# A change to a kernel

A Trainium2 kernel in raw Bass. Each change is traced through the code before it is run; then its result is given, and at the end why.

## The inputs

From the reference program:

~~~python
D_MODEL = 2048
BATCH = 1
SEQ = 256
DEPTH = 1
GRID_W = 64
N_META = 16
EPS = 1e-6
NEG_INF = -1e30
NA_HEADS = 8
NA_HEAD_DIM = 128
NA_WIN_ROWS = 8
NA_WIN_COLS = 16
NA_COL_BLOCK = 16
NA_KEY_COLS = NA_COL_BLOCK + NA_WIN_COLS
MLA_HEADS = 8
MLA_Q_RANK = 512
MLA_KV_RANK = 256
MLA_NOPE_DIM = 128
MLA_ROPE_DIM = 64
MLA_V_DIM = 128
MLA_QK_DIM = MLA_NOPE_DIM + MLA_ROPE_DIM
ROPE_THETA = 10000.0
Q_BLOCK = 128
D_FF = 5632
CONV_W = 3
NA_WIDTH = NA_HEADS * NA_HEAD_DIM
MLA_WIDTH = MLA_HEADS * MLA_V_DIM
D_MIX = NA_WIDTH + MLA_WIDTH
IN_COLS = 3 * NA_WIDTH + MLA_Q_RANK + MLA_KV_RANK + MLA_ROPE_DIM
IN_SPLITS = [NA_WIDTH, 2 * NA_WIDTH, 3 * NA_WIDTH, 3 * NA_WIDTH + MLA_Q_RANK, 3 * NA_WIDTH + MLA_Q_RANK + MLA_KV_RANK]
CONV_WIDTH = 3
CONV_GROUPS = 8
D_CONV = D_MODEL // 2
HGRN_HEADS = 8
HGRN_DK = 128
HGRN_DV = (D_MODEL // 2) // HGRN_HEADS
D_HGRN_K = HGRN_HEADS * HGRN_DK
D_HGRN_V = HGRN_HEADS * HGRN_DV
CHUNK = 64
N_MOD = 6
D_IN = sum(SPLITS)
def setup_inputs(seed=0):
    out = dict(first_inputs(seed))
    for name, value in second_inputs(seed + 1).items():
        if name != "x":
            out[name + "_2"] = value
    return out
def setup_inputs(seed=0):
    import zlib
    import numpy as np
    out = dict(_drawn_inputs(seed))
    spreads = {}
    factors = {'conv_b': 8.0,
     'b_ada_2': 3.462,
     'norm_mix_g_2': 8.0,
     'lb_param_2': 39.951,
     'gnorm_g_2': 200.0,
     'norm_ffn_g_2': 64.0,
     'norm_final_g_2': 21.337}
    for name, (base, spread) in spreads.items():
        noise = np.random.default_rng([zlib.crc32(name.encode()), seed]).standard_normal(out[name].shape)
        drawn = base * np.exp(spread * noise) if base else spread * noise
        out[name] = __import__('jax').numpy.asarray(drawn.astype(out[name].dtype))
    for name, factor in factors.items():
        out[name] = (out[name] * factor).astype(out[name].dtype)
    return out
~~~

## The kernel

This version passes the check below. Parts that the changes do not touch are left out, as marked.

~~~python
from contextlib import ExitStack
import numpy as np
import concourse.bass as bass
from concourse import mybir
F32 = mybir.dt.float32
F32R = mybir.dt.float32r
ALU = mybir.AluOpType
ACT = mybir.ActivationFunctionType
AX = mybir.AxisListType
P = 128
D = 2048
KD = D // P
# ... lines 13 to 53 left out
        rot[i, 32 + i] = 1.0
    put("rot", rot)
    inv = np.float32(10000.0) ** (-np.arange(0, 64, 2, dtype=np.float32) / np.float32(64))
    ang = np.arange(T, dtype=np.float32)[None, :] * inv[:, None]
    put("cos", np.concatenate([np.cos(ang), np.cos(ang)], 0).astype(np.float32))
    put("sin", np.concatenate([np.sin(ang), np.sin(ang)], 0).astype(np.float32))
    qc = np.arange(P) % GRID
    start = np.clip(qc - WIN // 2, 0, GRID - WIN)
    kc = np.arange(SEQ) % GRID
    ok = (kc[None, :] >= start[:, None]) & (kc[None, :] < start[:, None] + WIN)
    put("namask", np.where(ok, 0.0, NEG).astype(np.float32))
    put("eps", np.full((P, 1), EPS, np.float32))
    return out
def level_masks():
    s = np.arange(P)[:, None]
    t = np.arange(P)[None, :]
    masks = [(s == t)]
    for m in LEVELS:
        masks.append((s // (2 * m) == t // (2 * m)) & ((s // m) % 2 == 0) & ((t // m) % 2 == 1))
# ... lines 73 to 78 stand in the diff
NGC = 3
X0, XQ, XKV, XB, XHID, XOC, XOH = "x", "q", "kv", "b", "hid", "oc", "oh"
PAIR = [(0, 128), (128, 128)]
Q0 = META - 2
QT = [(META, P), (META + P, P), (Q0, META - Q0)]
KT = [(META, P), (META + P, P), (0, META)]
class Gemm:
    def __init__(self, operand, t0, t1, tiles, banks):
        self.operand, self.t0, self.t1, self.tiles, self.banks = operand, t0, t1, tiles, banks
        self.slabs, self.use, self.done = [], [], 0
def make_plan():
    slabs, gemms, order = [], {}, []
    uses = [0] * 4
    parity = [0]
    def add(key, w, k0, nk, c0, ncols, operand, t0, t1, tiles=PAIR, banks=None):
        if banks is None:
            banks = ([0, 1], [2, 3])[parity[0]]
            parity[0] ^= 1
        banks = banks[:len(tiles)]
# ... lines 98 to 109 left out
    for g in range(2):
        add(("cq", g), "w_in", 0, 16, 3072 + 256 * g, 256, X0, Q0, T)
    add(("ckv", 0), "w_in", 0, 16, 3584, 256, X0, 0, T)
    add(("kpe", 0), "w_in", 0, 16, 3840, 64, X0, 0, T, [(0, 64)])
# ... lines 114 to 156 left out
    def start(self, name, gen, slow=False, front=False):
        self.named[name] = gen
        self.pumps[gen] = 0
        queue = self.slow if slow else self.quick
        queue.insert(0 if front else len(queue), gen)
# ... lines 162 to 191 left out
def pause(n):
    for _ in range(n):
        yield
# ... lines 195 to 210 left out
N_IN, N_CQ, N_CKV, N_B, N_A, N_FFN1, N_MIX2, N_FFN2 = range(8)
PAIR_BASE = {N_IN: 0, N_CQ: 8, N_CKV: 10}
# ... lines 213 to 220 left out
def build(nc, A, out):
    ctx = ExitStack()
    with ctx:
# ... lines 224 to 263 left out
        kpe = sb("kpe", [64, T])
        kpe2 = sb("kpe2", [64, T])
        shared = cursor[0]
        cq = sb("cq", [P, 4, T])
        ckv = sb("ckv", [P, 2, T])
# ... lines 269 to 333 left out
        def norm_src(n, i):
            if n == N_CQ:
                return cq[:, i, Q0:T]
            if n == N_CKV:
                return ckv[:, i, :]
# ... lines 339 to 361 left out
        def last_use(key, j):
            g = GEMMS[key]
            return s_bank[g.banks[j]], g.use[j]
# ... lines 365 to 452 left out
        def tensor_program(pe):
            lanes = Lanes()
            ada_done = [0]
            def gemm(key, ready=None, hold=False):
                g = GEMMS[key]
                x = OPERAND[g.operand]
                n = g.t1 - g.t0
                for j, b in enumerate(g.banks):
                    if g.use[j] > 1:
                        pe.wait_ge(s_bank[b], g.use[j] - 1)
                for i in g.slabs:
                    _, _, k0, nk, _, ncols = SLABS[i]
                    last = i == g.slabs[-1]
                    h = wh[i % NS][:, 0:nk * ncols].rearrange("p (c n) -> p c n", c=nk)
                    l = wl[i % NS][:, 0:nk * ncols].rearrange("p (c n) -> p c n", c=nk)
                    for c in range(nk):
                        k = k0 + c
                        if c == 0:
                            pe.wait_ge(s_lo, 2 * i + 1)
                        if c == nk // 2:
                            pe.wait_ge(s_lo, 2 * i + 2)
                        if ready is not None:
                            ready(k)
                        end = last and c == nk - 1
                        for j, (o, w) in enumerate(g.tiles):
                            dst = ps[g.banks[j]][0:w, 0:n]
                            pe.matmul(dst, h[:, c, o:o + w], x[:, 0, k, g.t0:g.t1], start=(k == 0), stop=False)
                            pe.matmul(dst, h[:, c, o:o + w], x[:, 1, k, g.t0:g.t1], start=False, stop=False)
                            m = pe.matmul(dst, l[:, c, o:o + w], x[:, 0, k, g.t0:g.t1], start=False, stop=end)
                            if c == nk - 1 and j == len(g.tiles) - 1:
                                m.then_inc(s_slab, 1)
                        if c in ticks(nk) and not (hold and last):
                            lanes.pump(c == nk - 1 or c == nk // 2 - 1)
# ... lines 486 to 520 left out
                pairs = NORM_CHUNKS[n] // 2
                bufs = pair_bufs(n)
                m = T - NORM_T0[n]
                if n:
                    pe.wait_ge(s_rs, n)
                for i in range(pairs):
                    pe.wait_ge(s_pd, PAIR_BASE[n] + i + 1)
                    pe.matmul(PX[2][:, 0:m], ones, bufs[i % len(bufs)][0][:, 0:m], start=(i == 0), stop=(i == pairs - 1)).then_inc(s_pp, 1)
            def square_sums(n):
                m = T - (NORM_T0[n] if n < 8 else 16)
                who = "b" if n == N_B else "a"
                count, bufs, bank = SQ_COUNT[n], sq_bufs(n), PX[2]
                pe.wait_ge(s_rs, n)
                if n == N_B:
                    pe.wait_ge(s_sq[who], SQ_ACT[n] + count - 1)
                pe.wait_ge(s_sp[who], SQ_POOL[n] + count - 3)
                pe.matmul(bank[:, 0:m], ones, sq_acc(n)[:, 0:m], start=True, stop=False)
                pe.wait_ge(s_sq[who], SQ_ACT[n] + count - 1)
                pe.matmul(bank[:, 0:m], ones, bufs[(count - 3) % len(bufs)][:, 0:m], start=False, stop=False)
# ... lines 540 to 549 stand in the diff
                yield from pause(2)
                pe.wait_ge(s_kr, 1)
                pe.matmul(PX[1][0:64, 0:T], C("rot", 64, 64), kpe[:, :], start=True, stop=True).then_inc(s_krp, 1)
            def finish(n, *after):
                while lanes.running(*after):
                    yield
                yield from pause(2)
                square_sums(n)
                yield
# ... lines 559 to 565 stand in the diff
                    if k == 15:
                        pe.wait_ge(s_acc, i + 1)
                        if g:
                            pe.wait_ge(s_mod, g)
                        for j in range(4):
                            m = pe.transpose(PX[3][:, 128 * j:128 * j + 128], ada_acc[:, 128 * j:128 * j + 128], ident)
                        m.then_inc(s_apm, 1)
                        yield
                        ada_done[0] = g + 1
            def mod_until(g):
                while ada_done[0] < g:
                    lanes.pump()
            def rstds(lane):
                bank, k2, q2 = PX[lane], lane_r[lane], lane_p[lane]
                pe.matmul(bank[:, 0:T], ones, k2[:, :], start=True, stop=True)
                for j, (t, _) in enumerate(QT):
                    m = pe.matmul(bank[:, 400 + j:401 + j], q2[:, t:t + P], ones[:, 0:1], start=True, stop=True)
                m.then_inc(s_lpe[lane], 1)
            def attend(lane, ACT_EV, DVE_EV, n, v, qk, keys_of):
# ... lines 585 to 637 left out
                yield from attend(lane, MLA_ACT, MLA_DVE, n, v, [(q, k), (qr, kr)], lambda j: T)
            def na(j, p):
                lane, n = j, p
                q, k, v = sets_of(2 * p + j, j)
                yield from pause(PAUSES[4])
                if n == 0:
                    pe.wait_ge(s_kr, 4)
                pe.wait_ge(s_lact[lane], event(NA_ACT, "a3", n))
                rstds(lane)
                yield MORE
                yield MORE
                yield MORE
                yield from pause(PAUSES[5])
                pe.wait_ge(s_lact[lane], event(NA_ACT, "sq", n))
                yield from attend(lane, NA_ACT, NA_DVE, n, v, [(q, k)], keys_na)
            pe.wait_ge(s_cst, 16)
            pair_sums(N_IN)
            x_in = normed(N_IN)
# ... lines 656 to 663 stand in the diff
                if o[0] == "m":
                    lanes.drain("latent", "key_rope")
                    gemm_by_head(("qup", p), normed(N_CQ) if p == 0 else None)
                    lanes.reach(LAST_SCORES, "mla0", "mla1")
                    gemm_by_head(("kvup", p), normed(N_CKV) if p == 0 else None)
                    lanes.drain("mla0", "mla1")
                    lanes.start("mla1", mla(1, p), front=True)
                    lanes.start("mla0", mla(0, p), front=True)
                    if p == 3:
                        lanes.start("fin_b", finish(N_B, "mla0", "mla1"))
                    continue
                n = "qkv".index(o[0])
                gemm(("na", p, n))
                if o[0] == "v":
                    lanes.drain("na0", "na1")
                    lanes.start("na1", na(1, p), front=True)
                    lanes.start("na0", na(0, p), front=True)
            lanes.start("fin_a", finish(N_A, "na0", "na1"))
# ... lines 682 to 702 left out
            def hgrn(p):
# ... lines 704 to 707 left out
                for j in range(2):
                    pe.wait_ge(*last_use(("i", p), j))
# ... lines 710 to 718 left out
                for lv in range(8):
                    bank = (bA, bB)[lv % 2]
                    q, k = (hq, hk) if lv == 0 else (hQs[lv % 2], hKs[lv % 2])
                    if lv == 0:
                        for j in range(2):
                            pe.wait_ge(*last_use(("q", p), j))
# ... lines 725 to 792 left out
        def gpsimd_program(pool):
            lanes = Lanes()
            ada_done = [0]
            def gemm(key, hold=False):
                for i in GEMMS[key].slabs:
                    nk = SLABS[i][3]
                    last = i == GEMMS[key].slabs[-1]
                    for c in sorted(ticks(nk)):
                        if not (hold and last):
                            lanes.pump(c == nk - 1 or c == nk // 2 - 1)
            def norm_lows(n):
                t0 = NORM_T0[n]
                m = T - t0
                bufs = nx_bufs(n)
                for i in range(1, NORM_CHUNKS[n], 2):
                    if NORM_SHIFT[n]:
                        pool.wait_ge(s_ny, NORM_Y[n] + i // 2 + 1)
                    else:
                        pool.wait_ge(s_nh, NORM_X[n] + i + 1)
                    pool.tensor_tensor(NORM_DST[n][:, 1, i, t0:T], bufs[i % len(bufs)][:, 0:m],
                                       NORM_DST[n][:, 0, i, t0:T].bitcast(F32), ALU.subtract).then_inc(s_nlp, 1)
                    if i % 4 == 3:
                        yield
            def squares(n, i):
                who = "b" if n == N_B else "a"
                count, bufs = SQ_COUNT[n], sq_bufs(n)
                m = T - (NORM_T0[n] if n < 8 else 16)
                if 1 <= i < count - 2:
                    pool.wait_ge(s_sq[who], SQ_ACT[n] + i + 1)
                    if i > 1:
                        pool.wait_ge(s_sp[who], SQ_POOL[n] + i - 1)
# ... lines 824 to 833 stand in the diff
                    yield
                yield from pause(2)
                yield
                yield from norm_lows(n)
            def attend():
                yield MORE
                yield from pause(PAUSES[0])
                for j in range(3):
                    for _ in range(5):
                        yield MORE
                    yield from pause(PAUSES[1] if j < 2 else PAUSES[2])
                    yield MORE
                    yield from pause(PAUSES[3])
                    yield MORE
                    yield MORE
            def mla(j, p):
                lane, n = 2 + j, p
                q2, k2 = lane_p[lane][0:64, Q0:T], lane_r[lane][0:64, :]
                pool.wait_ge(s_lact[lane], event(MLA_ACT, "a2", n))
# ... lines 853 to 862 left out
            def na(j, p):
                pool.wait_ge(s_bias[j], 96 * (p + 1))
                pool.tensor_tensor(na_bias[j][:, :, META:T], na_bias[j][:, :, META:T],
                                   C("namask", 256).unsqueeze(1).to_broadcast([P, 2, 256]), ALU.add).then_inc(s_nab[j], 1)
                yield from pause(PAUSES[4])
                for _ in range(3):
                    yield MORE
                yield from pause(PAUSES[5])
                yield from attend()
                squares(N_A, 2 * p + j)
            def ada():
                w = A["w_ada_2"].rearrange("(c p) n -> p c n", p=P)
                def fetch(i):
                    g, k = divmod(i, 16)
                    if i >= NADA:
                        pool.wait_ge(s_acc, i - NADA + 1)
                    pool.dma_start(ada_raw[i % NADA][:, :], w[:, k, 512 * g:512 * g + 512]).then_inc(s_ada[i % NADA], 16)
                for lane in range(4):
# ... lines 881 to 887 stand in the diff
                        fetch(i + AHEAD)
                    yield
                    if k == 15:
                        yield
                        ada_done[0] = g + 1
            def mod_until(g):
                while ada_done[0] < g:
                    lanes.pump()
            pool.memset(small[:, 251:252], 1.0).then_inc(s_one, 1)
            for h in range(HEADS):
# ... lines 898 to 906 stand in the diff
                if o[0] == "m":
                    lanes.drain("latent")
                    gemm(("qup", p))
                    lanes.reach(LAST_SCORES, "mla0", "mla1")
                    gemm(("kvup", p))
                    lanes.drain("mla0", "mla1")
                    lanes.start("mla1", mla(1, p), front=True)
                    lanes.start("mla0", mla(0, p), front=True)
                    if p == 3:
                        lanes.start("fin_b", finish(N_B, "mla0", "mla1"))
                    continue
                gemm(("na", p, "qkv".index(o[0])))
                if o[0] == "v":
                    lanes.drain("na0", "na1")
                    lanes.start("na1", na(1, p), front=True)
                    lanes.start("na0", na(0, p), front=True)
            lanes.start("fin_a", finish(N_A, "na0", "na1"))
            lanes.drain("fin_b")
# ... lines 925 to 984 left out
            for q in range(4):
                x = H[:, 4 * q + 1, 16:T]
                pool.wait_ge(s_rr, 9)
                pool.wait_ge(*last_use((2, "down", 1, 2 * q), 1))
                pool.tensor_tensor(x, x, rstd[:, 0:SEQ], ALU.mult).then_inc(s_fp, 1)
        def scalar_program(act):
# ... lines 991 to 1003 left out
            def gemm(key, hold=False):
                for i in GEMMS[key].slabs:
                    nk = SLABS[i][3]
                    held = hold and i == GEMMS[key].slabs[-1]
                    split(2 * (i + 1) if held else 2 * (i + 2) + 1)
                    for c in range(nk):
                        if held:
                            continue
                        if c in ticks(nk):
                            lanes.pump(c == nk - 1 or c == nk // 2 - 1)
                        if c == nk // 2 - 1:
                            split(2 * (i + 3))
# ... lines 1016 to 1022 left out
                    evicted = 1
                for c in range(nk):
                    if c == nk - 1:
                        if not lanes.reached(LAST_SCORES, *held):
                            lanes.pump()
                            lanes.reach(LAST_SCORES, *held)
                            c = nk
                        for head in range(evicted, 2):
                            evict(head)
                    if c < nk and c in ticks(nk):
                        lanes.pump(c == nk - 1 or c == nk // 2 - 1)
                    if c == nk // 2 - 1:
                        split(2 * (i + 3))
                lanes.reach(LAST_SCORES, *held)
            def ready_sqrt():
                act.activation(small[:, 250:251], small[:, 251:252], ACT.Sqrt)
            def pair_squares(n):
                bufs = pair_bufs(n)
                m = T - NORM_T0[n]
# ... lines 1042 to 1047 stand in the diff
            def root(n):
                m = T - (NORM_T0[n] if n < 8 else 16)
                if n in PAIR_BASE:
                    act.wait_ge(s_pp, PAIR_BASE[n] + NORM_CHUNKS[n] // 2)
                else:
                    act.wait_ge(s_ss, SQ_ORDER.index(n) + 1)
                if n:
                    act.wait_ge(s_nx, NORM_X[n])
                act.activation(rstd[:, 0:m], PX[2][:, 0:m], ACT.Sqrt, bias=eps, scale=1.0 / (NORM_D[n] if n < 8 else D)).then_inc(s_rs, 1)
            def norm_his(n, slab_done):
                t0 = NORM_T0[n]
                m = T - t0
                count = NORM_CHUNKS[n]
                if slab_done:
                    act.wait_ge(s_slab, slab_done)
                def shifted(i):
                    if NORM_SHIFT[n] and i % 2:
                        x = nx_bufs(n)[i % len(nx_bufs(n))][:, 0:m]
                        act.activation(x, x, ACT.Identity, bias=norm_shift(n, i)).then_inc(s_ny, 1)
# ... lines 1067 to 1076 left out
                    else:
                        act.activation(h, x, ACT.Copy).then_inc(s_nh, 1)
                    if i >= 2:
                        shifted(i - 2)
                    if i == 11 and n > N_A:
                        split(halves[0] + 2)
                    if i % 4 == 3:
                        yield
                shifted(count - 2)
                shifted(count - 1)
            def squares(n, i, src, source_sem, value):
                who = "b" if n == N_B else "a"
                count, bufs = SQ_COUNT[n], sq_bufs(n)
                m = T - (NORM_T0[n] if n < 8 else 16)
                act.wait_ge(source_sem, value)
                if i == 0:
                    act.activation(sq_acc(n)[:, 0:m], src, ACT.Square).then_inc(s_sq[who], 1)
                else:
                    if i > len(bufs):
# ... lines 1096 to 1107 stand in the diff
            def finish(n, slab_done, *after):
                while lanes.running(*after):
                    yield
                yield from pause(2)
                root(n)
                yield
                yield from norm_his(n, slab_done)
            def evac(key, j, w, dst, part=0):
                if part:
                    act.wait_ge(s_part, part)
                else:
                    act.wait_ge(s_slab, done(key))
                s, use = last_use(key, j)
                act.activation(dst, ps[GEMMS[key].banks[j]][0:w, 0:GEMMS[key].t1 - GEMMS[key].t0], ACT.Copy).then_inc(s, 1)
            def attend(lane, PE_EV, DVE_EV, n, dst, keys_of):
                bank, pb, ptb, pt2, vt, cc = PX[lane], lane_p[lane], lane_pt[lane], lane_r[lane], lane_vt[lane], lane_c[lane]
                rq = cc[:, 4:7]
                yield MORE
                act.wait_ge(s_lpe[lane], event(PE_EV, "vt", n))
# ... lines 1127 to 1160 left out
            def mla(j, p):
                lane, n, head = 2 + j, p, 2 * p + j
                sqa, sqb = lane_p[lane], lane_pt[lane][0:64, :, :].rearrange("p a b -> p (a b)")[:, 0:T]
                for dst, src, key, b in ((sqa[:, Q0:T], mla_q[j][:, Q0:T], "qup", 2 * j), (sqb[:, Q0:T], mla_qr[j][0:64, Q0:T], "qup", 2 * j + 1),
                                         (lane_r[lane][:, :], mla_k[j][:, :], "kvup", 2 * j)):
                    act.wait_ge(*last_use((key, p), b))
# ... lines 1167 to 1174 left out
            def na(j, p):
# ... lines 1176 to 1179 left out
                act.wait_ge(*last_use(("na", p, 0), j))
                act.activation(lane_p[lane][:, Q0:T], q[:, Q0:T], ACT.Square).then_inc(s_lact[lane], 1)
                act.wait_ge(*last_use(("na", p, 1), j))
                act.activation(lane_r[lane][:, :], k[:, :], ACT.Square).then_inc(s_lact[lane], 1)
                yield from pause(PAUSES[4])
                yield from rstds(lane, NA_PE, n, 128)
                yield MORE
                yield from pause(PAUSES[5])
                yield from attend(lane, NA_PE, NA_DVE, n, out_a[:, head, Q0:T], keys_na)
                squares(N_A, head, out_a[:, head, Q0:T], s_lact[lane], event(NA_ACT, "out", n))
            act.dma_start(vec[:, :], A["vecs"]).then_inc(s_vec, 16)
            act.dma_start(cst[:, :], A["consts"]).then_inc(s_cst, 16)
            act.wait_ge(s_one, 1)
            ready_sqrt()
            pair_squares(N_IN)
            split(1)
            act.wait_ge(s_cst, 16)
            root(N_IN)
            emit(norm_his(N_IN, 0))
            for g in range(2):
                gemm(("cq", g))
                for j in range(2):
                    evac(("cq", g), j, P, cq[:, 2 * g + j, Q0:T])
# ... lines 1203 to 1215 stand in the diff
                    lanes.drain("latent")
                    def query_out(j):
                        if p == 0 and j == 0:
                            act.wait_ge(s_nx, NORM_X[N_CKV + 1])
                        if p:
                            act.wait_ge(s_lpe[2 + j], event(MLA_PE, "s2", p - 1))
                        part = 0 if j else 2 * p + 1
                        evac(("qup", p), 2 * j, P, mla_q[j][:, Q0:T], part)
                        evac(("qup", p), 2 * j + 1, 64, mla_qr[j][0:64, Q0:T], part)
                    def key_value_out(j):
                        part = 0 if j else 2 * p + 2
                        evac(("kvup", p), 2 * j, P, mla_k[j][:, :], part)
                        evac(("kvup", p), 2 * j + 1, P, mla_v[j][:, :], part)
                    gemm_by_head(("qup", p), query_out, ("mla0", "mla1"))
                    gemm_by_head(("kvup", p), key_value_out)
                    lanes.drain("mla0", "mla1")
                    lanes.start("mla1", mla(1, p), front=True)
                    lanes.start("mla0", mla(0, p), front=True)
# ... lines 1234 to 1253 left out
            for g in range(8):
                gemm(("outa", g), hold=(g == 7))
                for j in range(2):
                    squares(N_FFN1, 2 * g + j, H[:, 2 * g + j, 14:T], *last_use(("outa", g), j))
            ready_sqrt()
            def ffn(b):
                gc_use = 2 * HALF * (b - 1)
                for f in range(2):
                    for g in range(HALF // 2):
                        gate, up = (b, "gate", f, g), (b, "up", f, g)
                        first_use = gc_use + HALF * f + 2 * g
                        def silu():
                            yield
                            for j in range(2):
                                act.wait_ge(*last_use(gate, j))
# ... lines 1269 to 1272 left out
                        for j in range(2):
# ... lines 1274 to 1280 left out
                            else:
                                s, _ = last_use(gate, j)
# ... lines 1283 to 1287 left out
                        for j in range(2):
                            u = first_use + j
                            act.wait_ge(*last_use(up, j))
# ... lines 1291 to 1293 left out
                    for g in range(8):
                        gemm((b, "down", f, g), hold=(f == 1 and g == 7))
                        for j in range(2):
                            if f == 1:
                                c = 2 * g + j
                                squares(N_MIX2 if b == 1 else 8, c, H[:, c, 16:T], *last_use((b, "down", 1, g), j))
# ... lines 1300 to 1333 left out
            for p in range(4):
                for n in "qfig":
# ... lines 1336 to 1340 left out
                    for j in range(2):
                        src, dst = ps[GEMMS[key].banks[j]][:, 0:SEQ], set_of(p)[n][:, j, :]
                        s, _ = last_use(key, j)
# ... lines 1344 to 1351 left out
            for p in range(4):
# ... lines 1353 to 1356 left out
                for j in range(2):
                    s, _ = last_use(("ac", p), j)
                    act.activation(cu[:, j, :], ps[GEMMS[("ac", p)].banks[j]][:, 0:SEQ], ACT.Copy).then_inc(s, 1)
                gemm(("ax", p))
                for j in range(2):
                    act.wait_ge(*last_use(("ax", p), j))
# ... lines 1363 to 1366 left out
                for j in range(2):
                    act.wait_ge(*last_use(("ab", p), j))
# ... lines 1369 to 1376 left out
            for gs in [(g,) for g in range(6)] + [(6, 7)]:
                for g in gs:
                    if g >= 2:
                        act.wait_ge(s_mg, 2 * (g - 2) + 2)
                    for n, buf in zip(("ga", "gb"), sgbuf[g % 2]):
# ... lines 1382 to 1386 left out
                        for j in range(2):
                            s, _ = last_use(key, j)
# ... lines 1389 to 1399 left out
            for g in range(8):
                gemm(("wo", g), hold=(g == 7))
                for j in range(2):
                    squares(N_FFN2, 2 * g + j, H[:, 2 * g + j, 16:T], *last_use(("wo", g), j))
# ... lines 1404 to 1415 left out
        def vector_program(dve):
# ... lines 1417 to 1427 left out
            def gemm(key, hold=False):
                for i in GEMMS[key].slabs:
                    nk = SLABS[i][3]
                    held = hold and i == GEMMS[key].slabs[-1]
                    split(2 * (i + 1) if held else 2 * (i + 2) + 1)
                    for c in range(nk):
                        if held:
                            continue
                        if c in ticks(nk):
                            lanes.pump(c == nk - 1 or c == nk // 2 - 1)
                        if c == nk // 2 - 1:
                            split(2 * (i + 3))
            def pair_squares(n):
                bufs = pair_bufs(n)
                m = T - NORM_T0[n]
                pairs = NORM_CHUNKS[n] // 2
                def add(i):
                    x, x1 = bufs[i % len(bufs)]
                    dve.wait_ge(s_pa, PAIR_BASE[n] + i + 1)
                    dve.wait_ge(s_pm, PAIR_BASE[n] + i + 1)
                    dve.tensor_tensor(x[:, 0:m], x[:, 0:m], x1[:, 0:m], ALU.add).then_inc(s_pd, 1)
                for i in range(pairs):
# ... lines 1450 to 1455 stand in the diff
                    if i:
                        add(i - 1)
                add(pairs - 1)
            def reciprocal(n):
                m = T - (NORM_T0[n] if n < 8 else 16)
                dve.wait_ge(s_rs, n + 1)
                dve.reciprocal(rstd[:, 0:m], rstd[:, 0:m]).then_inc(s_rr, 1)
            def norm_scales(n):
                t0 = NORM_T0[n]
                m = T - t0
                count = NORM_CHUNKS[n]
                def low(i):
                    x = nx_bufs(n)[i % len(nx_bufs(n))][:, 0:m]
                    h, l = NORM_DST[n][:, 0, i, t0:T], NORM_DST[n][:, 1, i, t0:T]
                    dve.wait_ge(s_nh, NORM_X[n] + i + 1)
                    if NORM_SHIFT[n]:
                        dve.scalar_tensor_tensor(out=l, in0=x, scalar=norm_shift(n, i), in1=h.bitcast(F32), op0=ALU.add, op1=ALU.subtract).then_inc(s_nlv, 1)
                    else:
# ... lines 1474 to 1477 left out
                    dve.wait_ge(s_nlv, NORM_HALF[n])
                for i in range(count):
                    if n == N_IN and i == 3:
                        split(2)
                    if n == N_IN and i in (6, 11):
                        split(halves[0] + 2)
                    old = i - len(nx_bufs(n))
                    if old >= 0 and old % 2:
                        dve.wait_ge(s_nlp, NORM_HALF[n] + old // 2 + 1)
                    elif old >= 0:
                        dve.wait_ge(s_nlv, NORM_HALF[n] + old // 2 + 1)
                    x = nx_bufs(n)[i % len(nx_bufs(n))][:, 0:m]
                    dve.scalar_tensor_tensor(out=x, in0=norm_src(n, i), scalar=norm_gain(n, i), in1=rstd[:, 0:m], op0=ALU.mult, op1=ALU.mult).then_inc(s_nx, 1)
                    if i >= 2 and i % 2 == 0:
                        low(i - 2)
                    if i == 11 and n > N_A:
                        split(halves[0] + 2)
                    if i % 4 == 3:
# ... lines 1496 to 1507 stand in the diff
            def finish(n, *after):
                while lanes.running(*after):
                    yield
                yield from pause(2)
                reciprocal(n)
                yield
                yield from norm_scales(n)
            def key_rope():
                dve.wait_ge(s_kp2, 1)
                dve.tensor_scalar(kpe[:, :], kpe[:, :], vec[0:64, VEC["mk_g"] + 1:VEC["mk_g"] + 2], None, ALU.mult).then_inc(s_kr, 1)
                yield from pause(2)
                dve.wait_ge(s_krp, 1)
                dve.tensor_tensor(lane_r[1][0:64, 0:T], PX[1][0:64, 0:T], sin, ALU.mult).then_inc(s_kr, 1)
                dve.tensor_tensor(kpe[:, :], kpe[:, :], cos, ALU.mult).then_inc(s_kr, 1)
                dve.wait_ge(s_kr, 3)
                dve.tensor_tensor(kpe[:, :], kpe[:, :], lane_r[1][0:64, 0:T], ALU.add).then_inc(s_kr, 1)
            def attend(lane, PE_EV, ACT_EV, DVE_EV, n, bias, keys_of):
                bank, pb, cc = PX[lane], lane_p[lane], lane_c[lane]
# ... lines 1526 to 1564 left out
            def mla(j, p):
# ... lines 1566 to 1574 left out
                dve.tensor_tensor(kr[:, :], kpe[:, :], r[0:64, :], ALU.mult).then_inc(s_ldve[lane], 1)
                yield from pause(PAUSES[5])
                dve.wait_ge(s_lpe[lane], event(MLA_PE, "rope", n))
                dve.tensor_tensor(sqa[0:64, Q0:T], PX[lane][0:64, 0:T - Q0], sin[:, Q0:T], ALU.mult).then_inc(s_ldve[lane], 1)
                dve.tensor_tensor(qr, qr, cos[:, Q0:T], ALU.mult).then_inc(s_ldve[lane], 1)
                dve.wait_ge(s_ldve[lane], event(MLA_DVE, "rc", n))
                dve.tensor_tensor(qr, qr, sqa[0:64, Q0:T], ALU.add).then_inc(s_ldve[lane], 1)
                yield from pause(PAUSES[6])
                yield from attend(lane, MLA_PE, MLA_ACT, MLA_DVE, n, None, lambda j: T)
            def na(j, p):
                lane, n = j, p
                q, k, v = sets_of(2 * p + j, j)
                bias = na_bias[j]
                def bias_of(t):
                    return bias[:, t, :] if t < 2 else bias[0:META - Q0, 0, 0:META]
                yield from pause(PAUSES[4])
                yield from rstds(lane, NA_ACT, n)
                dve.wait_ge(s_ldve[lane], event(NA_DVE, "rq", n))
                dve.scalar_tensor_tensor(out=k[:, :], in0=k[:, :], scalar=gq[:, 5:6], in1=lane_r[lane][:, :], op0=ALU.mult, op1=ALU.mult).then_inc(s_ldve[lane], 1)
                yield from pause(PAUSES[5])
# ... lines 1595 to 1601 stand in the diff
                    dve.wait_ge(s_ada[i % NADA], 16 * (i // NADA + 1))
                    if k == 0:
                        if g:
                            dve.wait_ge(s_apm, g)
                        dve.tensor_scalar(ada_acc[:, :], r, s, None, ALU.mult).then_inc(s_acc, 1)
                    else:
                        dve.wait_ge(s_acc, i)
                        dve.scalar_tensor_tensor(out=ada_acc[:, :], in0=r, scalar=s, in1=ada_acc[:, :], op0=ALU.mult, op1=ALU.add).then_inc(s_acc, 1)
                    yield
                    if k == 15:
                        yield
                        dve.wait_ge(s_apm, g + 1)
                        x = mod[:, 4 * g:4 * g + 4]
                        dve.tensor_reduce(x, PX[3][:, :].rearrange("p (a b) -> p a b", a=4), AX.X, ALU.add).then_inc(s_asum, 1)
                        dve.wait_ge(s_asum, g + 1)
                        dve.tensor_tensor(x, x, V("b_ada", 4 * g, 4), ALU.add).then_inc(s_mod, 1)
                        ada_done[0] = g + 1
            def mod_until(g):
                while ada_done[0] < g:
                    lanes.pump()
            gains = [0]
            def gain_of(k, name, groups):
                dst = one_sc[:, 16 * k:16 * k + 16]
                dve.wait_ge(s_mod, groups)
                dve.tensor_scalar(dst, mod[:, 16 + 48 * k:32 + 48 * k], 1.0, None, ALU.add).then_inc(s_gain, 1)
                dve.wait_ge(s_gain, gains[0] + 1)
                dve.tensor_tensor(dst, dst, V(name, 0, 16), ALU.mult).then_inc(s_gain, 1)
                gains[0] += 2
            def residual(key, j, c, t0, scale=None, old=None):
                s, use = last_use(key, j)
                new = ps[GEMMS[key].banks[j]][:, 0:T - t0]
                dst = H[:, c, t0:T]
                old = dst if old is None else old
                if scale is None:
                    dve.tensor_tensor(dst, new, old, ALU.add).then_inc(s, 1)
                else:
                    dve.scalar_tensor_tensor(out=dst, in0=new, scalar=scale, in1=old, op0=ALU.mult, op1=ALU.add).then_inc(s, 1)
            dve.wait_ge(s_vec, 16)
            pair_squares(N_IN)
# ... lines 1641 to 1648 stand in the diff
            dve.tensor_tensor(gq[:, 4:5], gq[:, 0:1], V("mk_g"), ALU.mult).then_inc(s_gq, 1)
# ... lines 1650 to 1656 stand in the diff
                if o[0] == "m":
                    lanes.drain("latent", "key_rope")
                    if p == 0:
                        dve.wait_ge(s_kr, 4)
                        dve.wait_ge(s_nx, NORM_X[N_CKV + 1])
                        for x in mla_qr + mla_kr:
                            dve.memset(x[64:P, :], 0.0).then_inc(s_pad, 1)
                    gemm(("qup", p))
                    lanes.reach(LAST_SCORES, "mla0", "mla1")
                    gemm(("kvup", p))
                    lanes.drain("mla0", "mla1")
                    lanes.start("mla1", mla(1, p), front=True)
                    lanes.start("mla0", mla(0, p), front=True)
                    if p == 3:
                        lanes.start("fin_b", finish(N_B, "mla0", "mla1"))
                    continue
                gemm(("na", p, "qkv".index(o[0])))
                if o[0] == "v":
# ... lines 1675 to 1694 left out
            for g in range(8):
                gemm(("outb", g))
                dve.wait_ge(s_slab, done(("outb", g)))
                for j in range(2):
                    c = 2 * g + j
                    s, _ = last_use(("outb", g), j)
# ... lines 1701 to 1706 left out
            for g in range(8):
# ... lines 1708 to 1713 left out
                for j in range(2):
                    c = 2 * g + j
                    dve.wait_ge(*last_use(("outb", g), j))
                    residual(("outa", g), j, c, 14, old=h2[:, c, 14:T] if c < 8 else None)
            def ffn(b):
                gc_use = 2 * HALF * (b - 1)
                for f in range(2):
                    for g in range(HALF // 2):
# ... lines 1722 to 1724 left out
                        if b == 1:
                            for j in range(2):
# ... lines 1727 to 1729 left out
                                s, _ = last_use(gate, j)
# ... lines 1731 to 1736 left out
                        for j in range(2):
                            u = first_use + j
                            gc = gct[u % NGC]
                            s, _ = last_use(up, j)
                            if b == 1:
                                dve.wait_ge(s_silu, u + 1)
                            else:
                                dve.wait_ge(*last_use(gate, j))
# ... lines 1745 to 1747 left out
                    for g in range(8):
# ... lines 1749 to 1752 left out
                        for j in range(2):
                            c = 2 * g + j
                            if f == 1:
                                dve.wait_ge(*last_use((b, "down", 0, g), j))
# ... lines 1757 to 1769 left out
            def hgrn(p):
# ... lines 1771 to 1829 left out
                for j in range(2):
                    dve.wait_ge(*last_use(("g", p), j))
# ... lines 1832 to 1841 left out
            for p in range(4):
                for n in "qfig":
                    key = (n, p)
                    gemm(key)
                    for j in range(2):
                        d, src, c = set_of(p)[n][:, j, :], ps[GEMMS[key].banks[j]][:, 0:SEQ], 2 * p + j
                        s, use = last_use(key, j)
# ... lines 1849 to 1857 left out
            for p in range(4):
                gemm(("ac", p))
                gemm(("ax", p))
                for j in range(2):
                    c = 2 * p + j
                    u, y = cu[:, j, :], cy[:, j, :]
                    s, _ = last_use(("ax", p), j)
                    dve.wait_ge(s_slab, done(("ax", p)))
                    dve.wait_ge(*last_use(("ac", p), j))
# ... lines 1867 to 1873 left out
                for j in range(2):
                    c = 2 * p + j
                    y = cy[:, j, :]
                    s, _ = last_use(("ab", p), j)
# ... lines 1878 to 1891 left out
            for gs in [(g,) for g in range(6)] + [(6, 7)]:
# ... lines 1893 to 1897 left out
                for g in gs:
# ... lines 1899 to 1901 left out
                    for j in range(2):
                        c = 2 * g + j
                        s, _ = last_use(("ya", g), j)
                        dve.wait_ge(*last_use(("ga", g), j))
# ... lines 1906 to 1908 left out
                    for j in range(2):
                        c = 2 * g + j
                        s, use = last_use(("yb", g), j)
                        dve.wait_ge(*last_use(("gb", g), j))
# ... lines 1913 to 1937 left out
            for c in range(KD):
                if c % 4 != 1:
                    x = H[:, c, 16:T]
                    dve.wait_ge(*last_use((2, "down", 1, c // 2), c % 2))
# ... lines 1942 to 1982 left out
~~~

## The check

Each version is built for the chip and then run in the instruction-level simulator with its race detector on. The run must end, and the outputs must be finite and agree with the reference within bounds. A version can fail by a data race, a semaphore race, a deadlock, NaN or inf, wrong values, a read of memory that it has not written, or a refusal by the build. The simulator fills memory that was never written with NaN and refuses most reads of bytes that still belong to an earlier tile.

## Change 1, to the kernel above

~~~diff
--- before.py
+++ after.py
@@ -73,6 +73,7 @@
     return np.concatenate(masks, 1).astype(np.float32)
 NR, NS = 3, 3
 NADA, AHEAD = 4, 3
+ADA_LEAD = 5
 MORE = "more"
 NXB = 3
 NSQ = 2
@@ -540,10 +541,9 @@
                 pe.wait_ge(s_sq[who], SQ_ACT[n] + count)
                 pe.matmul(bank[:, 0:m], ones, bufs[(count - 2) % len(bufs)][:, 0:m], start=False, stop=True).then_inc(s_ss, 1)
             def latent():
-                yield
+                yield from pause(2)
                 pair_sums(N_CQ)
-                yield
-                yield
+                yield from pause(3)
                 pair_sums(N_CKV)
                 yield
             def key_rope():
@@ -559,7 +559,7 @@
                 yield
                 yield
             def ada():
-                yield
+                yield from pause(ADA_LEAD)
                 for i in range(24 * 16):
                     g, k = divmod(i, 16)
                     yield
@@ -656,8 +656,8 @@
             gemm(("cq", 0), x_in)
             gemm(("cq", 1))
             gemm(("ckv", 0))
+            lanes.start("latent", latent())
             gemm(("kpe", 0))
-            lanes.start("latent", latent())
             lanes.start("key_rope", key_rope())
             for o in ORDER:
                 p = int(o[1])
@@ -824,10 +824,9 @@
                     acc = sq_acc(n)[:, 0:m]
                     pool.tensor_tensor(acc, acc, bufs[(i - 1) % len(bufs)][:, 0:m], ALU.add).then_inc(s_sp[who], 1)
             def latent():
-                yield
-                yield
+                yield from pause(4)
                 yield from norm_lows(N_CQ)
-                yield
+                yield from pause(2)
                 yield from norm_lows(N_CKV)
             def finish(n, *after):
                 while lanes.running(*after):
@@ -881,7 +880,7 @@
                     pool.wait_ge(s_lact[lane], event(NA_ACT, "out", 2) if lane < 2 else event(MLA_ACT, "out", 3))
                 for i in range(AHEAD):
                     fetch(i)
-                yield
+                yield from pause(ADA_LEAD)
                 for i in range(24 * 16):
                     g, k = divmod(i, 16)
                     if i + AHEAD < 24 * 16:
@@ -898,9 +897,10 @@
                 src = bass.AP(tensor=A["na_rpb"].tensor, offset=A["na_rpb"].offset + h * 465 + 4 * 31, ap=[[0, GRID], [1, ROW]])
                 pool.dma_start(spread[h].rearrange("(a b) -> a b", a=GRID), src).then_inc(s_spread, 16)
             emit(norm_lows(N_IN))
-            for key in (("cq", 0), ("cq", 1), ("ckv", 0), ("kpe", 0)):
+            for key in (("cq", 0), ("cq", 1), ("ckv", 0)):
                 gemm(key)
             lanes.start("latent", latent())
+            gemm(("kpe", 0))
             pool.wait_ge(s_cst, 16)
             for o in ORDER:
                 p = int(o[1])
@@ -1042,6 +1042,13 @@
                 for i in range(NORM_CHUNKS[n] // 2):
                     if n == N_IN:
                         act.wait_ge(s_h[2 * i // 4], 16)
+                    if n == N_CQ and i == 0:
+                        for g in range(2):
+                            for j in range(2):
+                                act.wait_ge(*last_use(("cq", g), j))
+                    if n == N_CKV:
+                        for j in range(2):
+                            act.wait_ge(*last_use(("ckv", 0), j))
                     if i >= len(bufs):
                         act.wait_ge(s_pp, PAIR_BASE[n] + i - len(bufs) + 1)
                     act.activation(bufs[i % len(bufs)][0][:, 0:m], norm_src(n, 2 * i), ACT.Square).then_inc(s_pa, 1)
@@ -1096,12 +1103,13 @@
                         act.wait_ge(s_sp[who], SQ_POOL[n] + i - len(bufs))
                     act.activation(bufs[(i - 1) % len(bufs)][:, 0:m], src, ACT.Square).then_inc(s_sq[who], 1)
             def latent():
-                yield
                 pair_squares(N_CQ)
+                yield from pause(3)
                 root(N_CQ)
+                pair_squares(N_CKV)
                 yield
                 yield from norm_his(N_CQ, 0)
-                pair_squares(N_CKV)
+                yield
                 root(N_CKV)
                 yield
                 yield from norm_his(N_CKV, 0)
@@ -1203,13 +1211,13 @@
             gemm(("ckv", 0))
             for j in range(2):
                 evac(("ckv", 0), j, P, ckv[:, j, :])
+            lanes.start("latent", latent())
             gemm(("kpe", 0))
             evac(("kpe", 0), 0, 64, kpe[:, :])
             act.wait_ge(*last_use(("kpe", 0), 0))
             act.activation(kpe2[:, :], kpe[:, :], ACT.Square).then_inc(s_kp2, 1)
             act.wait_ge(s_vec, 16)
             act.activation(cact, V("c", 0, 16), ACT.Silu).then_inc(s_cact, 1)
-            lanes.start("latent", latent())
             for o in ORDER:
                 p = int(o[1])
                 if o[0] == "m":
@@ -1450,6 +1458,13 @@
                     c = norm_src(n, 2 * i + 1)
                     if n == N_IN:
                         dve.wait_ge(s_h[(2 * i + 1) // 4], 16)
+                    if n == N_CQ and i == 0:
+                        for g in range(2):
+                            for j in range(2):
+                                dve.wait_ge(*last_use(("cq", g), j))
+                    if n == N_CKV:
+                        for j in range(2):
+                            dve.wait_ge(*last_use(("ckv", 0), j))
                     if i >= len(bufs):
                         dve.wait_ge(s_pd, PAIR_BASE[n] + i - len(bufs) + 1)
                     dve.tensor_tensor(bufs[i % len(bufs)][1][:, 0:m], c, c, ALU.mult).then_inc(s_pm, 1)
@@ -1496,12 +1511,13 @@
                         yield
                 low(count - 2)
             def latent():
-                yield
                 pair_squares(N_CQ)
+                yield from pause(3)
                 reciprocal(N_CQ)
+                pair_squares(N_CKV)
                 yield
                 yield from norm_scales(N_CQ)
-                pair_squares(N_CKV)
+                yield
                 reciprocal(N_CKV)
                 yield
                 yield from norm_scales(N_CKV)
@@ -1595,7 +1611,7 @@
                 dve.wait_ge(s_nab[j], p + 1)
                 yield from attend(lane, NA_PE, NA_ACT, NA_DVE, n, bias_of, keys_na)
             def ada():
-                yield
+                yield from pause(ADA_LEAD)
                 for i in range(24 * 16):
                     g, k = divmod(i, 16)
                     s, r = cact[:, k:k + 1], ada_raw[i % NADA][:, :]
@@ -1641,8 +1657,10 @@
             split(1)
             reciprocal(N_IN)
             emit(norm_scales(N_IN))
-            for key in (("cq", 0), ("cq", 1), ("ckv", 0), ("kpe", 0)):
+            for key in (("cq", 0), ("cq", 1), ("ckv", 0)):
                 gemm(key)
+            lanes.start("latent", latent())
+            gemm(("kpe", 0))
             dve.tensor_scalar(gq[:, 0:2], V("mq_g", 0, 2), sc_m, None, ALU.mult).then_inc(s_gq, 1)
             dve.tensor_scalar(gq[:, 2:3], V("na_q_g"), sc_n, None, ALU.mult).then_inc(s_gq, 1)
             dve.wait_ge(s_gq, 2)
@@ -1650,7 +1668,6 @@
             dve.tensor_tensor(gq[:, 5:6], gq[:, 2:3], V("na_k_g"), ALU.mult).then_inc(s_gq, 1)
             dve.wait_ge(s_gq, 4)
             dve.wait_ge(s_cst, 16)
-            lanes.start("latent", latent())
             lanes.start("key_rope", key_rope())
             for o in ORDER:
                 p = int(o[1])
~~~

### Trace

1. Hunks in order.
 - A constant `ADA_LEAD = 5`.
 - PE `latent`: pauses of 2 and 3 around `pair_sums` (PX[2], `s_rs`, `s_pd`, `s_pp`).
 - PE `ada`: 5 leading yields instead of 1.
 - PE main: `latent` started before `gemm(("kpe", 0))`.
 - Pool `latent`: pauses 4 and 2 around `norm_lows` (nx buffers, `s_nh`, `s_nlp`). Pool `ada`: 5 yields after the first fetches. Pool main: start before kpe.
 - ACT `pair_squares`: waits on `s_bank` for cq and ckv. ACT `latent`: `pair_squares(N_CKV)` moved between `root(N_CQ)` and `norm_his(N_CQ)`. ACT main: earlier start.
 - DVE: the same waits, the same move of `pair_squares(N_CKV)` (between `reciprocal(N_CQ)` and `norm_scales(N_CQ)`), `ada` 5 yields, earlier start.

2. Does each engine meet the others at matching pumps? Number pumps from the start of `latent`.
 - ACT: pump 1 `pair_squares(N_CQ)`; pumps 2 and 3 idle; pump 4 `root(N_CQ)` and `pair_squares(N_CKV)`; pump 5 `norm_his(N_CQ)` to its yield at i = 3; pump 6 the tail; pump 7 `root(N_CKV)`; pump 8 `norm_his(N_CKV)`.
 - DVE: pump 1 squares and adds; pump 4 `reciprocal(N_CQ)` and CKV squares; pump 5 `norm_scales(N_CQ)`; pump 6 `low(2)`; pump 7 `reciprocal(N_CKV)`; pump 8 `norm_scales(N_CKV)`.
 - PE: pump 3 `pair_sums(N_CQ)`; pump 6 `pair_sums(N_CKV)`.
 - Pool: pump 5 `norm_lows(N_CQ)` with i = 1, 3 and its yield; pump 8 `norm_lows(N_CKV)`.
 Every consumer is at or after its producer's pump. Within pump 5, ACT waits on DVE's `s_nx`, DVE's `low` waits on ACT's `s_nh`, and they alternate as they did in the old order.

3. Counts on those waits. `PAIR_BASE` is 0, 8, 10; CQ has 4 chunks (two pairs), CKV one pair.
 PE at pump 3 waits `s_pd` 9, then 10; DVE's two adds give them. `root(N_CQ)` waits `s_pp` 10, from the two matmuls. PE at pump 6 waits `s_rs` 2 and `s_pd` 11: `root(N_CQ)` is the second root, and the CKV add is the eleventh. `root(N_CKV)` waits `s_pp` 11. Nothing is short.

4. Can PE, now blocked inside the kpe gemm, hold up the splits that free it? Let i be the kpe slab.
 Before its c loop, ACT and DVE call `split(2 * (i + 2) + 1)`, which goes to the first half of slab i+2, in slot (i+2) % 3 = (i-1) % 3. That slot needs only slab i-1, the last of ckv, which PE issued before starting `latent`. At c = 7 comes `split(2 * (i + 3))`, the same slab's second half. Slab i's own low halves are asked for by earlier `split` calls. So PE's `s_lo` waits do not need anything behind ACT's `root(N_CQ)`, and ACT's and DVE's pump 1 do not need PE to finish kpe. The body of `split` is left out, but these arguments show no cycle.

5. Are cq and ckv written before the first square? ACT issues `evac(("cq", g), ...)` and `evac(("ckv", 0), ...)` before starting `latent`. Issue is not completion, and the Trainium skill's VectorE page warns that a same-engine read after write still needs a semaphore.
 The added `act.wait_ge(*last_use(("cq", g), j))` and its DVE twin cover all four cq chunks at i = 0, and the ckv lines cover both ckv chunks. The evacuation increments exactly that semaphore through `last_use`. With alternating banks, cq 0 and ckv share banks 0 and 1, cq 1 and kpe share bank 2; values rise by ACT evacuations only, so kpe's later increment cannot stand in for an earlier one. `norm_scales` reads the same tensors later on DVE. Closed by the new waits.

6. PX[2], used by both sums. `pair_sums(N_CKV)` starts only after `pe.wait_ge(s_rs, n)` with n = 2, so `root(N_CQ)` has finished its read. The kpe matmul writes a bank from `ps[g.banks[j]]`, numbers 0 to 3. Whether `PX[2]` is distinct from those stands in left-out lines; however, `latent` formerly ran inside later gemms that use the same four banks, so overlap with such gemms is not new.

7. The pair buffers, now refilled for CKV sooner. ACT's CKV square of bufs[0][0] follows `root(N_CQ)`, which waited `s_pp` 10, so PE has read both CQ pairs, and through `s_pd` DVE has finished its adds. DVE's CKV write follows `reciprocal(N_CQ)`, whose `dve.wait_ge(s_rs, n + 1)` comes after that root. Closed.

8. Do pair buffers overlap nx buffers? Their definitions are left out. If they did, `norm_scales(N_CQ)` would now overwrite CKV squares before PE sums them at pump 6.
 The old order gives evidence. There ACT wrote bufs[0][0] right after `norm_his(N_CQ)`, with no wait on `s_nlp` or on the last `s_nlv`. Chunks 1 and 3 are read by Pool, and chunk 2 by DVE's `low(2)`, none of them ordered before that ACT write. Overlap with the buffers of these chunks would have raced already, so the ACT half is likely separate. The DVE half, bufs[0][1], is not settled by this, since DVE writes it in its own order; it remains an unseen risk, and a pair sharing only one half would be odd.

9. `rstd`. `root(N_CQ)` waits `s_nx` at `NORM_X[1]`, so the input scales have read it. The moved CKV squares do not touch `rstd`. `root(N_CKV)` still waits `NORM_X[2]`, all four CQ scales. Closed.

10. X0 while CQ is normalised. `norm_his(N_CQ, 0)` writes `NORM_DST[N_CQ]`, now possibly during kpe, which reads X0. Operand names differ (`XQ`, `X0`), and the na gemms that `latent` formerly overlapped also stand after these projections. Their operand lines are left out.

11. Constants in time. PE's `ones` and ACT's `eps` follow their own `s_cst` waits near the start. DVE waits `s_vec` before `pair_squares(N_IN)`, so gains from `vec` are loaded. Pool's later `pool.wait_ge(s_cst, 16)` is not needed by `norm_lows`, which takes only nx and destination tensors. ACT's late `s_vec` wait guards `cact`, not `latent`.

12. `key_rope`: still started after kpe on PE and DVE. DVE waits `s_kp2`, which ACT raises after evacuating kpe. ACT might first stop in `root(N_CQ)` for PE's pump 3, already inside PE's kpe gemm or the same later pump. No loop.

13. `ada`: PE, Pool and DVE all gain four yields, so their relative positions hold: DVE accumulates at step k and PE's transpose waits `s_acc`; Pool's fetch still waits `s_acc` at i - NADA + 1. `mod_until` keeps pumping until `ada_done`, so a later finish is absorbed. PX[3] is merely touched later, with the same `s_apm` waits.

14. Weighing: nothing printed fails. The riskiest new access is the CKV pair buffers being rewritten before CQ's normalisation; their reuse is closed by `act.wait_ge(s_pp, PAIR_BASE[n] + NORM_CHUNKS[n] // 2)`, and the cq and ckv reads by the added `last_use` waits. The residual doubt is the unseen placement of bufs[0][1] and the unprinted tick count. The forecast is a pass.

Verdict before the run: it passes the check (chance of passing: 83 in 100).

### Result

The version passed the check. It also gave the right result on a Trainium2 chip.

## Why change 1 passed

A near version failed with a data race:

~~~text
RaceCondition: Single-core race (core 0)
READ(cq_93) without proper synchronization with prior op WRITE(cq_93) which is Activation instruction #43, but this READ is only synchronized with Activation instructions through #42.
Prior Instruction I-25905 : ACT Activation wait:S[slab_multiplied]>=4 out=[dt.float32@cq_93_set+558:[[1088, 128], [1, 258]]] in=[dt.float32@ps2_set:[[512, 128], [1, 258]], 0, 1, 0] func=ActivationFunctionType.Copy  update:S[bank_read2]++1
Current Instruction I-25924 : ACT Activation out=[dt.float32@lp2_125_set:[[272, 128], [1, 258]]] in=[dt.float32@cq_93_set+558:[[1088, 128], [1, 258]], 0, 1, 0] func=ActivationFunctionType.Square  update:S[pair_act_squared]++1
~~~

From that version to this one:

~~~diff
--- before.py
+++ after.py
@@ -1043,4 +1043,8 @@
                     if n == N_IN:
                         act.wait_ge(s_h[2 * i // 4], 16)
+                    if n == N_CQ and i == 0:
+                        for g in range(2):
+                            for j in range(2):
+                                act.wait_ge(*last_use(("cq", g), j))
                     if n == N_CKV:
                         for j in range(2):
@@ -1455,4 +1459,8 @@
                     if n == N_IN:
                         dve.wait_ge(s_h[(2 * i + 1) // 4], 16)
+                    if n == N_CQ and i == 0:
+                        for g in range(2):
+                            for j in range(2):
+                                dve.wait_ge(*last_use(("cq", g), j))
                     if n == N_CKV:
                         for j in range(2):
~~~

The delicate spot is the earlier `lanes.start("latent", latent())`, now ahead of `gemm(("kpe", 0))`, so the first squares no longer stand behind ACT's wait on the `kpe` evacuation. What keeps ACT's first squares right is the block under `if n == N_CQ and i == 0:` with `act.wait_ge(*last_use(("cq", g), j))`.

The near version lacks just these lines. Its message names a Copy into `cq_93_set+558`, updating `bank_read2`, and a Square reading the same bytes. Since 2·272 + 14 = 558, this is chunk 2: g = 1, j = 0. The read was ordered only through #42; the write is #43. Bank reuse does not cover that write: the `ckv` matmuls reuse banks 0 and 1 and so wait for the first two copies, while bank 2 is next reused by `kpe`.

Before the change, ACT started `latent` after `act.wait_ge(*last_use(("kpe", 0), 0))`, behind the bank 2 reuse. DVE's `key_rope` had waited `s_kp2`, which ACT raises after evacuating `kpe`, before DVE's first squares, and that covers chunk 3 too.

The deciding rule, in keeping with the message and the VectorE skill page (which also measures a ScalarE accumulator output read stale): issue order on ACT or DVE does not by itself make the engine's write visible to its own later read; a wait or an explicit drain does. The version also gave the right result on a chip; no chip run of the near version is shown.

The trace in hindsight. Step 5 decided it: it asked whether `cq` and `ckv` are complete before the first square and closed that with the added `last_use` waits, which the near version's failure confirms for ACT's read of chunk 2; the DVE twin is not tested apart. The counts in steps 2, 3, 7 and 13 recompute. 

Steps 6, 8 and 10 rested on left-out lines (`PX`, buffer placement, operands), and step 4 on an assumed single `kpe` slab and the unseen `split` body. The pass settles for the simulator that no race or deadlock arises there, including the doubt over `bufs[0][1]`; it does not show the layout itself.

To carry over. When a consumer is started earlier, past a wait that it had relied on only indirectly, check that each buffer it reads is still covered by a wait or an explicit drain that proves its write complete, even when writer and reader share an engine.
